# A change to a kernel

A Trainium2 kernel in Tile. Each change is traced through the code before it is run; then its result is given, and at the end why.

## The inputs

From the reference program:

~~~python
D_MODEL = 1024
BATCH = 1
SEQ = 256
DEPTH = 1
HEAD_DIM = 64
RWKV_HEADS = 12
RWKV_WIDTH = RWKV_HEADS * HEAD_DIM
DECAY_LORA = 64
ICLR_LORA = 64
GATE_LORA = 128
ATTN_GROUPS = ((128, 1), (512, 4), (2048, 16))
HEADS_PER_GROUP = 4
ATTN_HEADS = HEADS_PER_GROUP * len(ATTN_GROUPS)
ATTN_WIDTH = ATTN_HEADS * HEAD_DIM
ATTN_OUT_WIDTH = HEADS_PER_GROUP * HEAD_DIM
ATTN_BLOCK = 128
ROPE_THETA = 10000.0
D_FF = -(-8 * D_MODEL // (3 * 256)) * 256
SHIFT_WIDTH = 3 * RWKV_WIDTH + DECAY_LORA + ICLR_LORA + GATE_LORA
IN_WIDTH = SHIFT_WIDTH + 3 * ATTN_WIDTH + 2 * D_MODEL
NORM_EPS = 1e-6
GN_EPS = 64e-5
DEPTH_2 = 2
N_META = 16
BLOCK = 128
N_PAD = BLOCK - N_META
FOX_HEADS = 8
FOX_HEAD_DIM = D_MODEL // 16
FOX_WIDTH = FOX_HEADS * FOX_HEAD_DIM
GLA_HEADS = 4
GLA_WIDTH = D_MODEL // 2
GLA_DV = GLA_WIDTH // GLA_HEADS
GLA_DK = GLA_DV // 2
GLA_KWIDTH = GLA_HEADS * GLA_DK
GLA_GATE_RANK = 16
GLA_GATE_TEMP = 16.0
D_FF_2 = ((8 * D_MODEL // 3 + 127) // 128) * 128
def setup_inputs(seed=0):
    out = dict(first_inputs(seed))
    for name, value in second_inputs(seed + 1).items():
        if name != "x":
            out[name + "_2"] = value
    return out
def setup_inputs(seed=0):
    import zlib
    import numpy as np
    out = dict(_drawn_inputs(seed))
    spreads = {}
    factors = {'w2': 8.0,
     'lnx_b': 4.845,
     'g_gla_out_2': 11.777,
     'g_post_ffn1_2': 3.055,
     'g_pre_ffn2_2': 4.045,
     'g_post_ffn2_2': 5.836,
     'b_f_2': 46.968,
     'g_post_mix_2': 3.161}
    for name, (base, spread) in spreads.items():
        noise = np.random.default_rng([zlib.crc32(name.encode()), seed]).standard_normal(out[name].shape)
        drawn = base * np.exp(spread * noise) if base else spread * noise
        out[name] = __import__('jax').numpy.asarray(drawn.astype(out[name].dtype))
    for name, factor in factors.items():
        out[name] = (out[name] * factor).astype(out[name].dtype)
    return out
~~~

## The kernel

This version passes the check below. Parts that the changes do not touch are left out, as marked.

~~~python
import numpy as np
from contextlib import ExitStack
import concourse.bass as bass
import concourse.tile as tile
from concourse import mybir
from concourse.masks import make_identity
F32 = mybir.dt.float32
F32R = mybir.dt.float32r
AF = mybir.ActivationFunctionType
ALU = mybir.AluOpType
AX = mybir.AxisListType
PSUM = bass.MemoryType.PSUM
P = 128
D = 1024
KT = 8
DFF = 2816
FT = 22
EPS = 1e-6
NM = 16
class Net:
    def __init__(self, tc, I, O):
        self.tc, self.nc, self.I, self.O = tc, tc.nc, I, O
        self.n = 0
        self.set_, self.set_load, self.set_users = None, None, []
        self.bg = None
    def dbg(self, name, ap):
        pass
    def nm(self, s):
        self.n += 1
        return f"{s}_{self.n}"
    def setup(self, ctx):
        tc, nc = self.tc, self.nc
        self.cp = ctx.enter_context(tc.tile_pool(name="const", bufs=1))
        self.wp = ctx.enter_context(tc.tile_pool(name="wts", bufs=1))
        self.gp = ctx.enter_context(tc.tile_pool(name="glob", bufs=1))
        self.pp = ctx.enter_context(tc.tile_pool(name="ps", bufs=1, space=PSUM))
        self.ident = self.cp.tile([P, P], F32, name="ident")
        make_identity(nc, self.ident)
        self.ones = self.cp.tile([P, P], F32, name="ones")
        nc.vector.memset(self.ones, 1.0)
        self.h = self.cp.tile([P, KT, 272], F32, name="h")
        cv = self.cp.tile([P, 3], F32, name="cv")
        self.eps, self.pln2, self.gne = [cv[:, i:i + 1] for i in range(3)]
        for t_, v in ((self.eps, EPS), (self.pln2, float(10.0 * np.log(2.0))), (self.gne, 64e-5)):
            nc.vector.memset(t_, v)
    def ev(self, shape=(P, 272), dt=F32, tag="ev", bufs=8):
        return self.gp.tile(list(shape), dt, tag=tag, name=self.nm(tag), bufs=bufs)
    def big(self, shape, dt=F32):
        return self.sp.tile(list(shape), dt, tag="big", name=self.nm("big"), bufs=7)
    def xt(self, T):
        return self.gp.tile([P, KT, T], F32R, tag="x", name=self.nm("x"), bufs=2)
    def psmm(self, shape=(P, 512)):
        return self.pp.tile(list(shape), F32, tag="mm", name=self.nm("mm"), bufs=4)
    def psx(self, shape=(P, 512)):
        return self.pp.tile(list(shape), F32, tag="px", name=self.nm("px"), bufs=4)
    def wload(self, src, k, c):
        raw = self.wp.tile([P, k, c], F32, tag="raw", name=self.nm("raw"), bufs=3)
        self.nc.sync.dma_start(raw, src)
        return raw
    def wsplit(self, raw, k, c0, c=P):
        hi = self.wp.tile([P, k, c], F32R, tag="whi", name=self.nm("whi"), bufs=4)
        lo = self.wp.tile([P, k, c], F32R, tag="wlo", name=self.nm("wlo"), bufs=4)
        r = raw[:, :, c0:c0 + c]
        self.nc.scalar.activation(hi, r, AF.Copy)
        self.nc.vector.tensor_tensor(lo, r, hi.bitcast(F32), op=ALU.subtract)
        return hi, lo
    def wview(self, w, k0, k, c0, c):
        return w[k0 * P:(k0 + k) * P, c0:c0 + c].rearrange("(k p) n -> p k n", p=P)
    def mm3(self, ps, w, x, ks, first, last, kx0=0, t0=0, T=None):
        hi, lo = w
        n = len(ks)
        for i, k in enumerate(ks):
            xh, xl = x(kx0 + k)
            if T is not None:
                xh, xl = xh[:, t0:t0 + T], xl[:, t0:t0 + T]
            m = self.nc.tensor.matmul
            m(ps, hi[:, k, :], xh, start=first and i == 0, stop=False)
            m(ps, hi[:, k, :], xl, start=False, stop=False)
            m(ps, lo[:, k, :], xh, start=False, stop=last and i == n - 1)
    def load_x(self, x):
        nc = self.nc
        xt = self.gp.tile([P, 2, D], F32, tag="fgb", name="xtok", bufs=1)
        nc.sync.dma_start(xt, x.rearrange("(a p) d -> p a d", p=P))
        for k in range(KT):
            p_ = self.psx((P, 256))
            for a in range(2):
                nc.tensor.transpose(p_[:, a * P:(a + 1) * P], xt[:, a, k * P:(k + 1) * P], self.ident)
            nc.vector.tensor_copy(self.h[:, k, NM:], p_)
    def load_meta(self):
        nc = self.nc
        mt = self.wp.tile([16, D], F32, tag="raw", name="mt", bufs=3)
        nc.gpsimd.dma_start(mt, self.I["meta_tokens_2"])
        p_ = self.psx((P, P))
        for k in range(KT):
            nc.tensor.transpose(p_[:, k * 16:(k + 1) * 16], mt[:, k * P:(k + 1) * P], self.ident[:16, :16])
        nc.vector.tensor_copy(self.h[:, :, :NM], p_.rearrange("p (k t) -> p k t", k=KT))
    def proj(self, w, x, c0, n, T, t0, out):
        m = 0
        while m < n:
            c = min(2, n - m)
            raw = self.wload(self.wview(w, 0, KT, c0 + m * P, c * P), KT, c * P)
            for s in range(c):
                p_ = self.psmm((P, T))
                self.mm3(p_, self.wsplit(raw, KT, s * P), x, range(KT), True, True, t0=t0, T=T)
                out(m + s, p_)
            m += c
            if self.bg is not None:
                next(self.bg, None)
    def rstd(self, ss_ps, T, scale=1.0 / D, bias=None, out=None):
        nc = self.nc
        r = self.gp.tile([P, T], F32, tag="rstd", name=self.nm("rstd"), bufs=2) if out is None else out
        self.act(r, ss_ps, AF.Ln, bias=self.eps if bias is None else bias, scale=scale)
        self.act(r, r, AF.Exp, scale=-0.5)
        return r
    def act(self, out, in_, func, **kw):
        tc, nc = self.tc, self.nc
        name = {AF.Exp: "natural_log_exp_and_others", AF.Ln: "natural_log_exp_and_others",
                AF.Silu: "silu_and_others", AF.Sigmoid: "sigmoid_and_others"}.get(func)
        if name is None:
            assert func == AF.Tanh
            name = self.set_ if self.set_ in ("silu_and_others", "sigmoid_and_others") else "silu_and_others"
        dep = mybir.DependencyInfo(mybir.DependencyClass.NoSync, mybir.DependencyReason.DATA)
        if name != self.set_:
            ld = nc.scalar.preload_act_table_set(name).ins
            for i in self.set_users + ([self.set_load] if self.set_load is not None else []):
                tc.add_manual_dep(ld, i.name, dep, reason="table")
            self.set_, self.set_load, self.set_users = name, ld, []
        i = nc.scalar.activation(out, in_, func, **kw).ins
        tc.add_manual_dep(i, self.set_load.name, dep, reason="table")
        self.set_users.append(i)
    def prenorm(self, h, g, T):
        nc = self.nc
        xh, xl = self.xt(T), self.xt(T)
        acc = self.ev((P, T), tag="acc", bufs=2)
        for k in range(KT):
            self.prenorm_k(h, g, T, k, xh, xl, acc)
        return self.prenorm_end(xh, xl, acc, T)
    def to_next(self, g, h, T, f, row=None):
        nc = self.nc
        st = []
        def after(k):
            if k == 0:
                st.extend([self.xt(T + (2 if row is not None else 0)) for _ in range(2)])
                st.append(self.ev((P, T), tag="acc", bufs=2))
                if row is not None:
                    a, b = [t_[:, :, T:T + 1].rearrange("p k o -> p (k o)") for t_ in st[:2]]
                    nc.scalar.activation(a, row(), AF.Copy)
                    nc.vector.tensor_tensor(b, row(), a.bitcast(F32), op=ALU.subtract)
                    for t_ in st[:2]:
                        nc.gpsimd.memset(t_[:, :, T + 1:].bitcast(F32), 0.0)
            self.prenorm_k(h, g() if callable(g) else g, T, k, *st)
        f(after)
        return self.prenorm_end(*st, T)
    def prenorm_k(self, h, g, T, k, xh, xl, acc):
        nc = self.nc
        nc.scalar.activation(xh[:, k, :T], h[:, k, :], AF.Copy, scale=g[:, k:k + 1])
        nc.vector.scalar_tensor_tensor(xl[:, k, :T], h[:, k, :], g[:, k:k + 1], xh[:, k, :T].bitcast(F32),
                                       op0=ALU.mult, op1=ALU.subtract)
        if k == 0:
            nc.scalar.activation(acc, h[:, k, :], AF.Square)
        else:
            sq = self.ev((P, T))
            nc.scalar.activation(sq, h[:, k, :], AF.Square)
            nc.vector.tensor_add(acc, acc, sq)
    def prenorm_end(self, xh, xl, acc, T):
        ss = self.psx((P, T))
        self.nc.tensor.matmul(ss, self.ones, acc, start=True, stop=True)
        r = self.rstd(ss, T)
        return (lambda k: (xh[:, k, :], xl[:, k, :])), r
    def ffn(self, x, rstd, w_in, w_out, T, g_post, h, after, extra=0):
# ... lines 171 to 201 left out
    def proj_post(self, w, kgs, x, T, g, h, after):
        nc = self.nc
        fg = self.gp.tile([P, KT, T], F32, tag="fgb", name=self.nm("fgb"), bufs=1)
        acc = None
        ss = None
        for cp in range(4):
            raws = [self.wload(self.wview(w, k0, kn, cp * 256, 256), kn, 256) for k0, kn in kgs]
            for s in range(2):
                m = 2 * cp + s
                p_ = self.psmm((P, T))
                for raw, (k0, kn) in zip(raws, kgs):
                    self.mm3(p_, self.wsplit(raw, kn, s * P), x, range(kn), k0 == 0, k0 + kn == kgs[-1][0] + kgs[-1][1], kx0=k0)
                sq = self.ev((P, T), tag="acc", bufs=2) if m == 0 else self.ev((P, T))
                nc.scalar.activation(sq, p_, AF.Square)
                nc.scalar.activation(fg[:, m, :], p_, AF.Copy, scale=g[:, m:m + 1])
                if m == 0:
                    acc = sq
                elif m < KT - 1:
                    nc.vector.tensor_add(acc, acc, sq)
                else:
                    ss = self.psx((P, T))
                    nc.tensor.matmul(ss, self.ones, acc, start=True, stop=False)
                    nc.tensor.matmul(ss, self.ones, sq, start=False, stop=True)
        r = self.rstd(ss, T)
        for k in range(KT):
            t = self.ev((P, T))
            nc.vector.tensor_mul(t, fg[:, k, :], r)
            nc.vector.tensor_add(h[:, k, :], h[:, k, :], t)
            after(k)
    def merge(self, parts, T):
        nc = self.nc
        yh, yl = self.xt(T), self.xt(T)
        for cp in range(4):
            raws = [self.wload(self.wview(w, 0, kn, cp * 256, 256), kn, 256) for w, kn, _, _ in parts]
            for s in range(2):
                m = 2 * cp + s
                ys = []
                for raw, (_, kn, o, gate) in zip(raws, parts):
                    p_ = self.psmm((P, T))
                    self.mm3(p_, self.wsplit(raw, kn, s * P), o, range(kn), True, True)
                    y = self.ev((P, T))
                    nc.vector.scalar_tensor_tensor(y, gate[:, m, :], 1.0, p_, op0=ALU.add, op1=ALU.mult)
                    ys.append(y)
                nc.vector.tensor_add(ys[0], ys[0], ys[1])
                nc.scalar.activation(yh[:, m, :], ys[0], AF.Copy, scale=0.5)
                nc.vector.scalar_tensor_tensor(yl[:, m, :], ys[0], 0.5, yh[:, m, :].bitcast(F32),
                                               op0=ALU.mult, op1=ALU.subtract)
        return lambda k: (yh[:, k, :], yl[:, k, :])
RW = 768
NP = 6
E05 = float(np.exp(-0.5))
def consts1():
    c = {}
    f = np.arange(P)[:, None] % 64
# ... lines 256 to 278 left out
class Block1(Net):
    def start1(self, C):
        nc, cp, I = self.nc, self.cp, self.I
        T = 256
        rows = {}
        tiles = []
# ... lines 285 to 302 left out
        for pr, n in tiles:
            pt = self.psx((P, P))
            nc.tensor.transpose(pt[:, :n], pr[:n, :], self.ident[:n, :n])
            pc = cp.tile([P, n], F32, name=self.nm("pcol"))
# ... lines 307 to 309 left out
        self.sc = cp.tile([P, KT], F32, name="silu_c")
        self.act(self.sc, c1["c"], AF.Silu)
        self.mod = cp.tile([P, 48], F32, name="mod")
        h = self.h[:, :, NM:]
        self.h1 = h
        for _ in self.modulation([0, 4, 1, 5, 2, 6, 3, 7]):
# ... lines 316 to 325 left out
        xn = self.gp.tile([P, KT, T], F32, tag="fgb", name=self.nm("xn"), bufs=1)
        for k in range(KT):
            nc.vector.tensor_mul(xn[:, k, :], h[:, k, :], r)
        g1 = cp.tile([P, KT], F32, name="g1")
        nc.vector.scalar_tensor_tensor(g1, self.mod[:, 8:16], 1.0, c1["g_pre_mix"], op0=ALU.add, op1=ALU.mult)
        xh, xl = self.xt(T), self.xt(T)
        for k in range(KT):
            nc.vector.tensor_scalar(xn[:, k, :], xn[:, k, :], g1[:, k:k + 1], self.mod[:, k:k + 1], op0=ALU.mult, op1=ALU.add)
            nc.scalar.activation(xh[:, k, :], xn[:, k, :], AF.Copy)
            nc.vector.tensor_tensor(xl[:, k, :], xn[:, k, :], xh[:, k, :].bitcast(F32), op=ALU.subtract)
        self.dbg("h", xh.bitcast(F32))
        return lambda k: (xh[:, k, :], xl[:, k, :])
    def modulation(self, cols):
        nc = self.nc
        for c in cols:
            raw = self.wload(self.wview(self.I["w_ada"][0], 0, KT, c * 256, 256), KT, 256)
            ps = self.psmm((P, 256))
            for k in range(KT):
                g = 32 * (k % 4)
                nc.tensor.matmul(ps[g:g + 32, :], self.sc[:, k:k + 1].to_broadcast([P, 32]), raw[:, k, :],
                                 start=k < 4, stop=k >= 4, tile_position=(0, g))
            row = self.ev((P, 256))
            nc.vector.tensor_copy(row, ps)
            pt = self.psmm((P, 2, P))
            for j in range(2):
                nc.tensor.transpose(pt[:, j, :], row[:, j * P:(j + 1) * P], self.ident)
            m = self.mod[:, 2 * c:2 * c + 2]
            nc.vector.tensor_reduce(m, pt[:, :, 0:P:32], axis=AX.X, op=ALU.add)
            nc.vector.tensor_add(m, m, self.c1["b_ada"][:, 2 * c:2 * c + 2])
            yield
    def s3(self, shape=(P, 3, 256), dt=F32):
        return self.mp.tile(list(shape), dt, tag="s3", name=self.nm("s3"), bufs=18)
    def q4(self):
        return self.mp.tile([P, 1056], F32, tag="q4", name=self.nm("q4"), bufs=3)
    def e1(self, shape=(P, 256)):
        return self.mp.tile(list(shape), F32, tag="e1", name=self.nm("e1"), bufs=4)
    def g8(self, n=KT):
        return self.mp.tile([P, n, 256], F32, tag="g8", name=self.nm("g8"), bufs=2)
    def mixer1(self, x, C, ctx_pool, after):
        nc, I = self.nc, self.I
        T = 256
        self.mp = mp = ctx_pool.enter_context(self.tc.tile_pool(name="mix1", bufs=1))
        w = I["w_in"][0]
        one = mp.tile([P, 3 * 256 + 3 * 128 + 5 * 64 + 2 * 32], F32, name="one")
# ... lines 370 to 375 left out
        self.k1 = k
        dilr = self.s3((P, 768))
        nc.gpsimd.dma_start(dilr, C["dil"])
        self.dil = mp.tile([P, 768], F32R, name="dil")
        nc.vector.tensor_copy(self.dil, dilr)
        self.identr1 = mp.tile([P, P], F32R, name="identr1")
        nc.vector.tensor_copy(self.identr1, self.ident)
        lora = self.s3((P, RW))
        nc.gpsimd.dma_start(lora[0:64], I["w2"][0])
        nc.gpsimd.dma_start(lora[64:128], I["a2"][0])
        c1 = self.c1
        omu = mp.tile([P, 20], F32, name="omu")
        nc.vector.tensor_scalar(omu, c1["mu_shift"], -1.0, 1.0, op0=ALU.mult, op1=ALU.add)
        oka = mp.tile([P, 6], F32, name="oka")
        nc.vector.tensor_scalar(oka, c1["k_a"], -1.0, 1.0, op0=ALU.mult, op1=ALU.add)
        def shifted(m, p_, out):
            nc.scalar.activation(out, p_, AF.Copy, scale=omu[:, m:m + 1])
            nc.vector.scalar_tensor_tensor(out[:, 1:], p_[:, :T - 1], c1["mu_shift"][:, m:m + 1], out[:, 1:],
                                           op0=ALU.mult, op1=ALU.add)
        lw = mp.tile([P, 2, T], F32, name="lw")
        self.proj(w, x, 2304, 2, T, 0, lambda m, p_: shifted(18 + m, p_, lw[:, m, :]))
        self.act(lw[0:64, 0, :], lw[0:64, 0, :], AF.Tanh)
        self.act(lw[:, 1, :], lw[:, 1, :], AF.Sigmoid)
        sa = [[self.s3(), self.s3()] for _ in range(2)]
        for i, b in enumerate(("w0", "a0")):
            r = slice(64 * i, 64 * i + 64)
            for p in range(NP):
                z = self.psx((P, T))
                nc.tensor.matmul(z, lora[r, p * P:(p + 1) * P], lw[r, 0, :], start=True, stop=True)
                self.act(sa[p // 3][i][:, p % 3, :], z, AF.Sigmoid, bias=c1[b][:, p:p + 1])
        ys = []
        for hf in range(2):
            sg, aa = sa[hf]
            ops = [self.s3() for _ in range(4)]
            pv, bon = self.s3(), self.s3()
            pc = mp.tile([P, 3, 4], F32, tag="pc", name=self.nm("pc"), bufs=2)
            for p0, n in ((0, 2), (2, 1)):
                pk, pr = {}, {}
                for base, store in ((6, pk), (0, pr), (12, None)):
                    def out(m, p_):
                        t_ = pv[:, p0 + m, :] if store is None else self.e1()
                        shifted(base + 3 * hf + p0 + m, p_, t_)
                        if store is not None:
                            store[p0 + m] = t_
                    self.proj(w, x, (base + 3 * hf + p0) * P, n, T, 0, out)
                for p in range(p0, p0 + n):
                    self.rwkv_prep(p, 3 * hf + p, pk[p], pr[p], pv, sg, aa, *ops, bon, pc, oka)
            ys.append((self.rwkv_chain(*ops, pv, pc, C), bon))
        z = self.rwkv_out(ys, lw[:, 1, :])
        self.bg = self.modulation(range(8, 24))
        ga, gb = self.g8(), self.g8()
        gate = lambda dst, c0: self.proj(w, x, c0, 8, T, 0, lambda m, p_: nc.scalar.activation(dst[:, m, :], p_, AF.Copy))
        gate(ga, 4864)
        aq, ak = [[self.s3(), self.s3()] for _ in range(2)]
        for dst, c0, sc in ((aq, 2560, 0.125), (ak, 3328, 1.0)):
            def out(m, p_):
                q = self.ev((P, T))
                nc.scalar.activation(q, p_, AF.Copy, scale=sc)
                rp = self.psmm((P, T))
                nc.tensor.matmul(rp, k["rot"], q, start=True, stop=True)
                t_ = self.ev((P, T))
                nc.vector.tensor_mul(t_, rp, k["sin"])
                d = dst[m // 3][:, m % 3, :]
                nc.vector.tensor_mul(d, q, k["cos"])
                nc.vector.tensor_add(d, d, t_)
            self.proj(w, x, c0, 6, T, 0, out)
        av = [self.s3((P, RW)) for _ in range(2)]
        vf = [self.ev((P, T)) for _ in range(6)]
        self.proj(w, x, 4096, 6, T, 0, lambda m, p_: nc.scalar.activation(vf[m], p_, AF.Copy))
        for a in range(2):
            for m0, m1 in ((0, 4), (4, 6)):
                p_ = self.psmm()
                for m in range(m0, m1):
                    nc.tensor.transpose(p_[:, (m - m0) * P:(m - m0 + 1) * P], vf[m][:, a * P:(a + 1) * P], self.ident)
                nc.scalar.activation(av[a][:, m0 * P:m1 * P], p_[:, :(m1 - m0) * P], AF.Copy)
        ao = self.dilated(aq, ak, av)
        gate(gb, 5888)
        for _ in self.bg:
            pass
        self.bg = None
        self.dbg("z", self.zz[0][0].bitcast(F32))
        self.dbg("z1", self.zz[1][0].bitcast(F32))
        for m in (ga, gb):
            for kk in range(KT):
                self.act(m[:, kk, :], m[:, kk, :], AF.Tanh, scale=0.5)
        yx = self.merge([(I["w_a"][0], 6, z, ga), (I["w_b"][0], 2, ao, gb)], T)
        cp = self.cp
        gm = cp.tile([P, 3, KT], F32, name="gm")
        mod = self.mod
        nc.vector.tensor_mul(gm[:, 0, :], c1["g_post_mix"], mod[:, 16:24])
        nc.vector.scalar_tensor_tensor(gm[:, 1, :], mod[:, 32:40], 1.0, c1["g_pre_ffn"], op0=ALU.add, op1=ALU.mult)
        nc.vector.tensor_mul(gm[:, 2, :], c1["g_post_ffn"], mod[:, 40:48])
        self.gm = gm
        self.proj_post(I["w_out"][0], [(0, 8)], yx, T, gm[:, 0, :], self.h1, after)
    def rwkv_prep(self, p, pa, pk, pr, pv, sg, aa, kt_, rt_, bt_, kkt, bon, pc, oka):
        nc, c1, k1 = self.nc, self.c1, self.k1
        T = 256
        col = lambda n: c1[n][:, pa:pa + 1]
        cs, cm = self.ev((P, T)), self.ev((P, T))
        nc.vector.tensor_tensor_scan(cs, k1["rst"], sg[:, p, :], 0.0, op0=ALU.mult, op1=ALU.add)
        nc.vector.tensor_sub(cm, cs, sg[:, p, :])
        ep, em = self.ev((P, T)), self.ev((P, T))
        self.act(ep, cs, AF.Exp, scale=-E05)
        self.act(cm, cm, AF.Exp, scale=-E05)
        self.act(em, cs, AF.Exp, scale=E05)
        nc.vector.tensor_copy(pc[:, p, :], ep[:, 63::64])
        nc.vector.tensor_mul(rt_[:, p, :], pr, ep)
        sq = self.ev((P, T))
        nc.scalar.activation(sq, pk, AF.Square, scale=col("k_k"))
        ss = self.psmm((P, T))
        nc.tensor.matmul(ss, k1["bo"], sq, start=True, stop=True)
        nc.vector.tensor_scalar_max(sq, ss, 1e-24)
        self.act(sq, sq, AF.Ln, scale=float(2.0 ** 20))
        self.act(sq, sq, AF.Exp, scale=-0.5, bias=self.pln2)
        nc.vector.scalar_tensor_tensor(sq, pk, col("k_k"), sq, op0=ALU.mult, op1=ALU.mult)
        nc.vector.tensor_mul(kt_[:, p, :], sq, cm)
        nc.vector.tensor_mul(sq, sq, aa[:, p, :])
        nc.vector.tensor_mul(bt_[:, p, :], sq, em)
        k2 = self.ev((P, T))
        nc.vector.tensor_scalar(k2, aa[:, p, :], col("k_a"), oka[:, pa:pa + 1], op0=ALU.mult, op1=ALU.add)
        nc.vector.tensor_mul(k2, k2, pk)
        nc.vector.tensor_mul(kkt[:, p, :], k2, em)
        nc.vector.scalar_tensor_tensor(k2, pr, col("r_k"), k2, op0=ALU.mult, op1=ALU.mult)
        bs = self.psmm((P, T))
        nc.tensor.matmul(bs, k1["bo"], k2, start=True, stop=True)
        nc.vector.tensor_mul(bon[:, p, :], bs, pv[:, p, :])
    def rwkv_chain(self, kt_, rt_, bt_, kkt, pv, pc, C):
        nc, k1, mp = self.nc, self.k1, self.mp
        NB, NH, NP = 12, 6, 3
        rows = [slice(0, 64), slice(64, 128)]
        blk = lambda t_, h, b: t_[rows[h], b // 4, (b % 4) * 64:(b % 4) * 64 + 64]
        bc = lambda m, n: m.unsqueeze(1).to_broadcast([P, n, m.shape[1]])
        mm = nc.tensor.matmul
        an = self.s3((P, NB, 64))
        a32 = self.q4()[:, :1024].rearrange("p (a b) -> p a b", a=32)
        nc.gpsimd.memset(a32[:, NB:, :], 0.0)
        for b0 in range(0, NB, NH):
            ps = self.psx((P, NH, 64))
            for b in range(NH):
                for h in range(2):
                    mm(ps[rows[h], b, :], blk(kt_, h, b0 + b), blk(bt_, h, b0 + b), start=True, stop=True)
            nc.vector.tensor_tensor(an[:, b0:b0 + NH, :], ps, bc(k1["mA"], NH), op=ALU.mult)
        q32 = [slice(32 * q, 32 * q + 32) for q in range(4)]
        for q in range(4):
            o = 32 * (q % 2)
            nc.scalar.activation(a32[q32[q], :NB, :], an[q32[q], :, o:o + 32], AF.Copy)
        l = self.q4()
        nc.vector.transpose(l[:, :1024], a32.rearrange("p a b -> p b a"))
# ... lines 524 to 533 left out
        xa, xt = [self.q4()[:, :1024].rearrange("p (b j) -> p b j", b=32) for i in range(2)]
# ... lines 535 to 537 left out
        g32 = self.mp.tile([P, NB, 32], F32, tag="g32", name=self.nm("g32"), bufs=1)
# ... lines 539 to 543 left out
        for b0 in range(0, NB, NH):
# ... lines 545 to 552 left out
            for b in range(b0, b0 + NH):
                for i, (lh, rh) in enumerate(((g32, xa), (xa, g32))):
                    for q in range(4):
                        mm(ps[q32[q], i, b - b0, :], lh[q32[q], b, :], rh[q32[q], b, :], start=True, stop=True,
                           tile_position=(32 * q, 32 * q))
            for i in range(2):
                for q in range(4):
                    o = 32 * (q % 2)
                    nc.scalar.activation(x64[i][q32[q], b0:b0 + NH, o:o + 32], ps[q32[q], i], AF.Copy)
        g64 = self.s3((P, NB, 64))
        nc.gpsimd.tensor_copy(g64, bc(k1["eye64"], NB))
        tt = self.s3((P, NB, 64))
        for b0 in range(0, NB, NH):
            ps = self.psx((P, NH, 64))
# ... lines 567 to 569 left out
            nc.vector.copy_predicated(g64[:, b0:b0 + NH, :], bc(k1["m32"].bitcast(u32), NH), ps)
            ps = self.psx((P, NH, 64))
            for b in range(b0, b0 + NH):
                for h in range(2):
                    mm(ps[rows[h], b - b0, :], x64[0][rows[h], b, :], g64[rows[h], b, :], start=True, stop=True)
            nc.scalar.activation(tt[:, b0:b0 + NH, :], ps, AF.Copy)
        y = self.s3()
        S = None
        H2 = [(p, h) for p in range(NP) for h in range(2)]
        for c in range(4):
            B = lambda t_, p, h: blk(t_, h, 4 * p + c)
            tok = self.s3((P, 4, NP, 64))
            kv = self.s3((P, 4, NP, 64))
            akt, bbt, bkt, btok = [tok[:, i] for i in range(4)]
            ktok, vtok, R, U = [kv[:, i] for i in range(4)]
            for dst, lh, rh, m in ((akt, kkt, kt_, "mK"), (bbt, bt_, rt_, "mB"), (bkt, kkt, rt_, "mB")):
                ps = self.psx((P, NP, 64))
                for p, h in H2:
                    mm(ps[rows[h], p, :], B(lh, p, h), B(rh, p, h), start=True, stop=True)
                nc.vector.tensor_tensor(dst, ps, bc(k1[m], NP), op=ALU.mult)
            for dst, src in ((vtok, pv), (btok, bt_), (ktok, kkt)):
                ps = self.psx((P, NP, 64))
                for p, h in H2:
                    mm(ps[rows[h], p, :], B(src, p, h), self.ident[rows[h], rows[h]], start=True, stop=True)
                nc.scalar.activation(dst, ps, AF.Copy)
            ps = self.psx((P, NP, 64))
            for p, h in H2:
# ... lines 597 to 604 left out
            if c < 3:
                ps = self.psx((P, NP, 64))
                for p, h in H2:
                    mm(ps[rows[h], p, :], ktok[rows[h], p, :], vtok[rows[h], p, :], start=True, stop=False)
                    mm(ps[rows[h], p, :], btok[rows[h], p, :], U[rows[h], p, :], start=False, stop=True)
                S2 = mp.tile([P, NP, 64], F32, tag="S", name=self.nm("S"), bufs=2)
                if c:
                    nc.vector.tensor_add(S2, S, ps)
                    src = S2
                else:
                    src = ps
                nc.vector.tensor_tensor(S2, src, pc[:, :, c:c + 1].to_broadcast([P, NP, 64]), op=ALU.mult)
            ps = self.psx((P, NP, 64))
            for p, h in H2:
                mm(ps[rows[h], p, :], vtok[rows[h], p, :], bkt[rows[h], p, :], start=True, stop=False)
                if c:
                    mm(ps[rows[h], p, :], S[rows[h], p, :], B(rt_, p, h), start=False, stop=False)
                mm(ps[rows[h], p, :], U[rows[h], p, :], bbt[rows[h], p, :], start=False, stop=True)
            nc.scalar.activation(y[:, :, c * 64:(c + 1) * 64], ps, AF.Copy)
            if c < 3:
                S = S2
        return y
    def rwkv_out(self, ys, sgate):
        nc, c1, k1 = self.nc, self.c1, self.k1
        T = 256
        g2 = self.s3((P, RW))
        nc.gpsimd.dma_start(g2, self.I["g2"][0])
        zz = [(self.s3((P, 3, T), F32R), self.s3((P, 3, T), F32R)) for _ in range(2)]
        self.zz = zz
        for p in range(NP):
            y, bon = ys[p // 3]
            zh, zl = zz[p // 3]
            q = p % 3
            col = lambda n: c1[n][:, p:p + 1]
            d = self.psx((P, T))
            nc.tensor.matmul(d, k1["cen"], y[:, q, :], start=True, stop=True)
            sq = self.ev((P, T))
            nc.scalar.activation(sq, d, AF.Square)
            ss = self.psx((P, T))
            nc.tensor.matmul(ss, k1["bo"], sq, start=True, stop=True)
            r = self.ev((P, T))
            self.rstd(ss, T, scale=1.0 / 64.0, bias=self.gne, out=r)
            nc.vector.tensor_mul(r, r, d)
            nc.vector.tensor_scalar(r, r, col("lnx_w"), col("lnx_b"), op0=ALU.mult, op1=ALU.add)
            nc.vector.tensor_add(r, r, bon[:, q, :])
            g = self.psx((P, T))
            nc.tensor.matmul(g, g2[:, p * P:(p + 1) * P], sgate, start=True, stop=True)
            nc.vector.tensor_mul(r, r, g)
            nc.scalar.activation(zh[:, q, :], r, AF.Copy)
            nc.vector.tensor_tensor(zl[:, q, :], r, zh[:, q, :].bitcast(F32), op=ALU.subtract)
        return lambda k: (zz[k // 3][0][:, k % 3, :], zz[k // 3][1][:, k % 3, :])
    def dilated(self, aq, ak, av):
        nc = self.nc
        rows = [slice(0, 64), slice(64, 128)]
        ao = [self.s3((P, 2, 256), F32R) for _ in range(2)]
        self.ao = ao
        mm = nc.tensor.matmul
        o = None
        for s in range(4):
            r = rows[s % 2]
            m = lambda g: 2 * g + s // 2
            A, B, Cc = self.psx(), self.psx(), self.psx()
            for t_, c0, g, q, n, mc in ((A, 0, 0, 1, 256, 0), (A, 256, 1, 1, 256, 256), (B, 0, 2, 1, 256, 512),
                                        (Cc, 0, 0, 0, 128, 128), (Cc, 128, 1, 0, 128, 384), (Cc, 256, 2, 0, 128, 640)):
                mm(t_[:, c0:c0 + n], aq[m(g) // 3][r, m(g) % 3, q * P:(q + 1) * P], ak[m(g) // 3][r, m(g) % 3, :n], start=True, stop=False)
                mm(t_[:, c0:c0 + n], self.identr1, self.dil[:, mc:mc + n], start=False, stop=True)
            st = self.mp.tile([P, 10], F32, tag="dst", name=self.nm("dst"), bufs=2)
            nc.vector.tensor_reduce(st[:, 0:1], A, axis=AX.X, op=ALU.max, negate=True)
            nc.vector.tensor_reduce(st[:, 1:2], B[:, :256], axis=AX.X, op=ALU.max, negate=True)
            nc.vector.tensor_reduce(st[:, 2:3], Cc[:, :384], axis=AX.X, op=ALU.max, negate=True)
            nc.vector.tensor_tensor(st[:, 0:1], st[:, 0:1], st[:, 1:2], op=ALU.min)
            pr, pr0 = self.s3((P, 768)), self.s3((P, 384))
            for i, (t_, b, n, dst) in enumerate(((A, 0, 512, pr[:, :512]), (B, 0, 256, pr[:, 512:]), (Cc, 2, 384, pr0))):
                self.act(dst, t_[:, :n], AF.Exp, bias=st[:, b:b + 1], accum_out=st[:, 3 + i:4 + i])
            nc.vector.tensor_add(st[:, 6:7], st[:, 3:4], st[:, 4:5])
            nc.vector.tensor_copy(st[:, 7:8], st[:, 5:6])
            nc.vector.reciprocal(st[:, 8:10], st[:, 6:8])
            nc.vector.tensor_scalar_mul(pr, pr, st[:, 8:9])
            nc.vector.tensor_scalar_mul(pr0, pr0, st[:, 9:10])
            if s % 2 == 0:
                o = self.psx((P, 256))
            for g in range(3):
                pt = self.psx((P, 384))
                nc.tensor.transpose(pt[:, 0:128], pr0[:, g * P:(g + 1) * P], self.ident)
                nc.tensor.transpose(pt[:, 128:256], pr[:, g * 256:g * 256 + P], self.ident)
                nc.tensor.transpose(pt[:, 256:384], pr[:, g * 256 + P:(g + 1) * 256], self.ident)
                pts = self.s3((P, 384))
                if g == 1:
                    nc.vector.tensor_copy(pts, pt)
                else:
                    nc.scalar.activation(pts, pt, AF.Copy)
                c = slice((4 * g + s) * 64, (4 * g + s) * 64 + 64)
                mm(o[r, :], av[0][:, c], pts[:, 0:256], start=g == 0, stop=False, skip_group_check=True)
                mm(o[r, P:], av[1][:, c], pts[:, 256:384], start=False, stop=g == 2, skip_group_check=True)
            if s % 2:
                nc.scalar.activation(ao[0][:, s // 2, :], o, AF.Copy)
                nc.vector.tensor_tensor(ao[1][:, s // 2, :], o, ao[0][:, s // 2, :].bitcast(F32), op=ALU.subtract)
        return lambda k: (ao[0][:, k, :], ao[1][:, k, :])
# ... lines 703 to 710 left out
    mm = np.zeros((P, 16))
# ... lines 712 to 722 left out
class Block2(Net):
    def setup2(self, ctx, C):
        nc, I = self.nc, self.I
        T = 272
        self.sp = cp = ctx.enter_context(self.tc.tile_pool(name="work", bufs=1))
        msk = self.gt((P, 416))
        nc.gpsimd.dma_start(msk, C["foxmask"])
        self.foxmask = cp.tile([P, 416], F32R, name="foxmask")
        nc.vector.tensor_copy(self.foxmask, msk)
        self.ident_r = cp.tile([P, P], F32R, name="ident_r")
        nc.vector.tensor_copy(self.ident_r, self.ident)
        self.foxmeta = cp.tile([P, 16], F32, name="foxmeta")
        nc.gpsimd.dma_start(self.foxmeta, C["foxmeta"])
        self.sel = cp.tile([P, 8], F32, name="sel")
        nc.gpsimd.dma_start(self.sel, C["sel"])
        self.glamask = cp.tile([P, 5, P], F32, name="glamask")
# ... lines 739 to 751 left out
        self.pcol = cp.tile([P, n], F32, name="pcol2")
        nc.vector.tensor_copy(self.pcol, pt[:, :n])
        self.col = {k: self.pcol[:, a:a + m] for k, (a, m) in self.col.items()}
        for w in ("g_post_ffn1_2", "g_post_ffn2_2"):
            for l in range(2):
                g = cp.tile([P, KT], F32, name=f"{w}_{l}h")
                nc.vector.tensor_scalar_mul(g, self.col[w, l], 0.5)
                self.col[w, l] = g
        self.bf = cp.tile([P, 2], F32, name="bf")
# ... lines 761 to 763 left out
        self.wal = cp.tile([P, 2, 256], F32, name="wal")
        nc.gpsimd.dma_start(self.wal[32:48], I["w_alpha_up_2"].rearrange("l r n -> r l n"))
    def block2(self, x, r):
        T = 272
        h, c = self.h, self.col
        for l in range(2):
            I = self.I
# ... lines 771 to 784 left out
    def tok_major(self, vf, vt, vm):
        nc = self.nc
        for a in range(3):
            p_ = self.psx()
            n = 16 if a == 2 else P
            lo = 0 if a == 2 else 16 + a * P
            for k in range(4):
                nc.tensor.transpose(p_[:n, k * P:(k + 1) * P], vf[k][:, lo:lo + n], self.ident)
            nc.scalar.activation(vm if a == 2 else vt[:, a, :], p_[:n], AF.Copy)
    def mixer(self, x, rstd, l, q0, hq, after):
        nc, sp = self.nc, self.sp
        T = 272
        Tq = T - q0
        rq = rstd[:, q0:]
        w = self.I["w_in_2"][l]
        rawz = self.wp.tile([P, KT, P], F32, tag="raw", name=self.nm("raw"), bufs=3)
# ... lines 801 to 803 left out
        p_ = self.psmm((P, T))
        self.mm3(p_, self.wsplit(rawz, KT, 0), x, range(KT), True, True)
        fg = sp.tile([P, T], F32, tag="fg", name=self.nm("fg"), bufs=1)
        nc.vector.tensor_mul(fg, p_, rstd)
        ncum = sp.tile([P, T], F32, tag="ncum", name=self.nm("ncum"), bufs=1)
# ... lines 809 to 826 left out
        for nmv, c0 in (("gv", 2056), ("fv", 1024)):
# ... lines 828 to 830 left out
            m_ = sp.tile([16, 512], F32, tag=nmv + "m", name=self.nm(nmv), bufs=1)
# ... lines 832 to 841 left out
        gr = sp.tile([P, 4, Tq], F32, tag="gr", name=self.nm("gr"), bufs=1)
        self.proj(w, x, 2584, 4, Tq, q0, lambda m, p_: nc.vector.tensor_mul(gr[:, m, :], p_, rq))
        ma, mb = self.big([P, KT, Tq]), self.big([P, KT, Tq])
        of = self.fox(fq, fk, vt["fv"], ncum, q0)
        self.proj(w, x, 3096, 8, Tq, q0, lambda m, p_: nc.vector.tensor_mul(ma[:, m, :], p_, rq))
        self.proj(w, x, 4120, 8, Tq, q0, lambda m, p_: nc.vector.tensor_mul(mb[:, m, :], p_, rq))
        self.dbg(f"fox{l}", of.bitcast(F32))
        self.dbg(f"att{l}", att[0][0]); self.dbg(f"atb{l}", att[0][1]); self.dbg(f"at0{l}", att[1][0])
        rg, oraw = self.gla_out(att, vt["gv"], q0)
        self.act(gr, gr, AF.Silu)
        og = self.big([P, 8, Tq], F32R)
        for h in range(4):
            nc.vector.tensor_mul(oraw[h], oraw[h], rg[h])
            nc.vector.scalar_tensor_tensor(oraw[h], oraw[h], self.col["g_gla_out_2", l][:, h:h + 1], gr[:, h, :],
                                           op0=ALU.mult, op1=ALU.mult)
            nc.scalar.activation(og[:, h, :], oraw[h], AF.Copy)
            nc.vector.tensor_tensor(og[:, 4 + h, :], oraw[h], og[:, h, :].bitcast(F32), op=ALU.subtract)
        self.dbg(f"gla{l}", og.bitcast(F32))
        for m in (ma, mb):
            for k in range(KT):
                self.act(m[:, k, :], m[:, k, :], AF.Tanh, scale=0.5)
        y = self.merge([(w_, 4, (lambda k, o=o: (o[:, k, :], o[:, 4 + k, :])), g_) for w_, o, g_ in
                        ((self.I["w_fox_o_2"][l], of, ma), (self.I["w_gla_o_2"][l], og, mb))], Tq)
        self.proj_post(self.I["w_out_2"][l], [(0, 8)], y, Tq,
                       self.col["g_post_mix_2", l], hq, after)
    def logsig(self, z, bias, n, T, shape):
        nc = self.nc
        zb = self.gt(shape)
        a = self.gt(shape)
        for p in range(n):
            src, d = (z[p], zb[:, p]) if n > 1 else (z, zb)
            nc.scalar.activation(d, src, AF.Identity, bias=bias[p])
        nc.scalar.activation(a, zb, AF.Abs)
        self.act(a, a, AF.Exp, scale=-1.0)
        self.act(a, a, AF.Ln, bias=1.0)
        nc.vector.scalar_tensor_tensor(zb, zb, 0.0, a, op0=ALU.min, op1=ALU.subtract)
        return zb
    def gt(self, shape, dt=F32):
        return self.sp.tile(list(shape), dt, tag="gt", name=self.nm("gt"), bufs=4)
    def gla_att(self, gq, gk, cb, q0):
        nc, sp = self.nc, self.sp
        T = 272
        S = 1.0 / 16.0
        a4 = self.big([P, 8 * T])
        att = [a4[:, e * 768:(e + 1) * 768].rearrange("p (a b c) -> p a b c", a=2, b=3) for e in range(2)]
        at0 = [a4[:16, 1536:1536 + 2 * T].rearrange("p (a t) -> p a t", a=2),
               sp.tile([16, 2, T], F32, tag="at01", name=self.nm("at01"), bufs=1)]
# ... lines 889 to 908 left out
        def mm(out, e, kh, qh, p, s0, sn, t0, tn):
            nc.tensor.matmul(out, kh[rows[e], p, s0:s0 + sn], qh[rows[e], p, t0:t0 + tn], start=True, stop=True)
# ... lines 911 to 913 left out
        def blocks(ps, qh, kh, i):
            for e in range(2):
                for p in range(2):
                    for a in range(2):
                        b = NM + a * P
                        mm(ps[e][:, p, a, :], e, kh, qh, p, b, P, b, P)
                    if meta:
                        mm(meta[e][:, p, i, :], e, kh, qh, p, 0, 16, 0, 16)
        def merge(ps, i):
            for e in range(2):
                dst = att[e][:, :, 0:3:2, :]
                msk = self.glamask[:, i, :].unsqueeze(1).unsqueeze(1)
                if i == 0:
                    nc.vector.tensor_tensor(dst, ps[e], msk.to_broadcast([P, 2, 2, P]), op=ALU.mult)
                else:
                    nc.vector.copy_predicated(dst, msk.bitcast(mybir.dt.uint32).to_broadcast([P, 2, 2, P]), ps[e])
        qh, kh = level(128, False)
        ps = [self.psx((P, 2, P)) for e in range(2)]
# ... lines 932 to 947 left out
        ps = [self.psx((P, 2, 2, P)) for e in range(2)]
# ... lines 949 to 975 left out
    def gla_out(self, att, v, q0):
        nc = self.nc
        T = 272
        Tq = T - q0
        at, at0 = att
# ... lines 981 to 999 left out
    def fox(self, fq, fk, v, ncum, q0):
        nc, sp = self.nc, self.sp
        T = 272
        vt, vm = v
        of = self.big([P, 8, T - q0], F32R)
        pm = sp.tile([16, 8, 16], F32, tag="pm", name=self.nm("pm"), bufs=1)
        rows = [slice(0, 64), slice(64, 128)]
        sel = lambda h, n: self.sel[rows[h % 2], h:h + 1].to_broadcast([64, n])
        if not q0:
            ps = [self.psx((16, 4, 16)) for e in range(2)]
            sm = sp.tile([16, 4, 2, 16], F32, tag="sm", name=self.nm("sm"), bufs=1)
# ... lines 1011 to 1017 left out
            mx = sp.tile([16, 8], F32, tag="smx", name=self.nm("smx"), bufs=2)
# ... lines 1019 to 1021 left out
            mx = sp.tile([16, 8], F32, tag="smx", name=self.nm("smx"), bufs=2)
# ... lines 1023 to 1029 left out
        for p in range(4):
            o = self.psx((P, T))
            for e in range(2):
# ... lines 1033 to 1040 left out
                st = sp.tile([P, 6], F32, tag="st", name=self.nm("st"), bufs=3)
# ... lines 1042 to 1068 left out
class Kernel(Block1, Block2):
    def run(self, ctx, C, out):
        nc, I = self.nc, self.I
        T = 256
# ... lines 1073 to 1090 left out
_INS = """x c w_ada b_ada g_pre_mix g_post_mix w_in mu_shift w0 w2 a0 a2 g2 k_k k_a r_k lnx_w lnx_b w_a w_b w_out
# ... lines 1092 to 1094 left out
def kernel(**inputs):
# ... lines 1096 to 1098 left out
    arrays, I, C = {}, {}, {}
# ... lines 1100 to 1103 left out
    for name, a in arrays.items():
        ap = nc.dram_tensor(name, a.shape, mybir.dt.from_np(a.dtype), kind="ExternalInput").ap()
# ... lines 1106 to 1109 left out
    out = nc.dram_tensor("out_0", (256, D), F32, kind="ExternalOutput").ap()
# ... lines 1111 to 1116 left out
~~~

## The check

Each version is built for the chip and then run in the instruction-level simulator with its race detector on. The run must end, and the outputs must be finite and agree with the reference within bounds. A version can fail by a data race, a semaphore race, a deadlock, NaN or inf, wrong values, a read of memory that it has not written, or a refusal by the build. The simulator fills memory that was never written with NaN and refuses most reads of bytes that still belong to an earlier tile. Tile gives a tile its slot at its first write; tiles of one tag take their slots in the order in which the code first writes them, while other ready work may be reordered; a deadlock over slots is found when the kernel is built.

## Change 1, to the kernel above

~~~diff
--- before.py
+++ after.py
@@ -23,6 +23,8 @@
         self.n = 0
         self.set_, self.set_load, self.set_users = None, None, []
         self.bg = None
+        self.behind = None
+        self.nosync = mybir.DependencyInfo(mybir.DependencyClass.NoSync, mybir.DependencyReason.DATA)
     def dbg(self, name, ap):
         pass
     def nm(self, s):
@@ -74,7 +76,9 @@
             if T is not None:
                 xh, xl = xh[:, t0:t0 + T], xl[:, t0:t0 + T]
             m = self.nc.tensor.matmul
-            m(ps, hi[:, k, :], xh, start=first and i == 0, stop=False)
+            f = m(ps, hi[:, k, :], xh, start=first and i == 0, stop=False).ins
+            if i == 0 and self.behind is not None:
+                self.tc.add_manual_dep(f, self.behind.name, self.nosync, reason="order")
             m(ps, hi[:, k, :], xl, start=False, stop=False)
             m(ps, lo[:, k, :], xh, start=False, stop=last and i == n - 1)
     def load_x(self, x):
@@ -119,14 +123,13 @@
         if name is None:
             assert func == AF.Tanh
             name = self.set_ if self.set_ in ("silu_and_others", "sigmoid_and_others") else "silu_and_others"
-        dep = mybir.DependencyInfo(mybir.DependencyClass.NoSync, mybir.DependencyReason.DATA)
         if name != self.set_:
             ld = nc.scalar.preload_act_table_set(name).ins
             for i in self.set_users + ([self.set_load] if self.set_load is not None else []):
-                tc.add_manual_dep(ld, i.name, dep, reason="table")
+                tc.add_manual_dep(ld, i.name, self.nosync, reason="table")
             self.set_, self.set_load, self.set_users = name, ld, []
         i = nc.scalar.activation(out, in_, func, **kw).ins
-        tc.add_manual_dep(i, self.set_load.name, dep, reason="table")
+        tc.add_manual_dep(i, self.set_load.name, self.nosync, reason="table")
         self.set_users.append(i)
     def prenorm(self, h, g, T):
         nc = self.nc
@@ -228,19 +231,20 @@
             nc.vector.tensor_mul(t, fg[:, k, :], r)
             nc.vector.tensor_add(h[:, k, :], h[:, k, :], t)
             after(k)
-    def merge(self, parts, T):
+    def merge(self, parts, T, gates):
         nc = self.nc
         yh, yl = self.xt(T), self.xt(T)
         for cp in range(4):
-            raws = [self.wload(self.wview(w, 0, kn, cp * 256, 256), kn, 256) for w, kn, _, _ in parts]
+            gt = gates(cp)
+            raws = [self.wload(self.wview(w, 0, kn, cp * 256, 256), kn, 256) for w, kn, _ in parts]
             for s in range(2):
                 m = 2 * cp + s
                 ys = []
-                for raw, (_, kn, o, gate) in zip(raws, parts):
+                for raw, (_, kn, o), gate in zip(raws, parts, gt):
                     p_ = self.psmm((P, T))
                     self.mm3(p_, self.wsplit(raw, kn, s * P), o, range(kn), True, True)
                     y = self.ev((P, T))
-                    nc.vector.scalar_tensor_tensor(y, gate[:, m, :], 1.0, p_, op0=ALU.add, op1=ALU.mult)
+                    nc.vector.scalar_tensor_tensor(y, gate[s], 1.0, p_, op0=ALU.add, op1=ALU.mult)
                     ys.append(y)
                 nc.vector.tensor_add(ys[0], ys[0], ys[1])
                 nc.scalar.activation(yh[:, m, :], ys[0], AF.Copy, scale=0.5)
@@ -354,13 +358,11 @@
             nc.vector.tensor_add(m, m, self.c1["b_ada"][:, 2 * c:2 * c + 2])
             yield
     def s3(self, shape=(P, 3, 256), dt=F32):
-        return self.mp.tile(list(shape), dt, tag="s3", name=self.nm("s3"), bufs=18)
+        return self.mp.tile(list(shape), dt, tag="s3", name=self.nm("s3"), bufs=23)
     def q4(self):
         return self.mp.tile([P, 1056], F32, tag="q4", name=self.nm("q4"), bufs=3)
     def e1(self, shape=(P, 256)):
         return self.mp.tile(list(shape), F32, tag="e1", name=self.nm("e1"), bufs=4)
-    def g8(self, n=KT):
-        return self.mp.tile([P, n, 256], F32, tag="g8", name=self.nm("g8"), bufs=2)
     def mixer1(self, x, C, ctx_pool, after):
         nc, I = self.nc, self.I
         T = 256
@@ -404,7 +406,10 @@
                 nc.tensor.matmul(z, lora[r, p * P:(p + 1) * P], lw[r, 0, :], start=True, stop=True)
                 self.act(sa[p // 3][i][:, p % 3, :], z, AF.Sigmoid, bias=c1[b][:, p:p + 1])
         ys = []
+        yy = self.gp.tile([P, 2 * RW], F32, tag="fgb", name="yy", bufs=1)
         for hf in range(2):
+            if hf:
+                self.bg = self.modulation(range(8, 24))
             sg, aa = sa[hf]
             ops = [self.s3() for _ in range(4)]
             pv, bon = self.s3(), self.s3()
@@ -420,12 +425,9 @@
                     self.proj(w, x, (base + 3 * hf + p0) * P, n, T, 0, out)
                 for p in range(p0, p0 + n):
                     self.rwkv_prep(p, 3 * hf + p, pk[p], pr[p], pv, sg, aa, *ops, bon, pc, oka)
-            ys.append((self.rwkv_chain(*ops, pv, pc, C), bon))
-        z = self.rwkv_out(ys, lw[:, 1, :])
-        self.bg = self.modulation(range(8, 24))
-        ga, gb = self.g8(), self.g8()
-        gate = lambda dst, c0: self.proj(w, x, c0, 8, T, 0, lambda m, p_: nc.scalar.activation(dst[:, m, :], p_, AF.Copy))
-        gate(ga, 4864)
+            y = yy[:, hf * RW:(hf + 1) * RW].rearrange("p (a t) -> p a t", a=3)
+            self.rwkv_chain(*ops, pv, pc, C, y)
+            ys.append((y, bon))
         aq, ak = [[self.s3(), self.s3()] for _ in range(2)]
         for dst, c0, sc in ((aq, 2560, 0.125), (ak, 3328, 1.0)):
             def out(m, p_):
@@ -448,17 +450,26 @@
                 for m in range(m0, m1):
                     nc.tensor.transpose(p_[:, (m - m0) * P:(m - m0 + 1) * P], vf[m][:, a * P:(a + 1) * P], self.ident)
                 nc.scalar.activation(av[a][:, m0 * P:m1 * P], p_[:, :(m1 - m0) * P], AF.Copy)
-        ao = self.dilated(aq, ak, av)
-        gate(gb, 5888)
         for _ in self.bg:
             pass
         self.bg = None
+        z = self.rwkv_out(ys, lw[:, 1, :])
+        ao = self.dilated(aq, ak, av)
         self.dbg("z", self.zz[0][0].bitcast(F32))
         self.dbg("z1", self.zz[1][0].bitcast(F32))
-        for m in (ga, gb):
-            for kk in range(KT):
-                self.act(m[:, kk, :], m[:, kk, :], AF.Tanh, scale=0.5)
-        yx = self.merge([(I["w_a"][0], 6, z, ga), (I["w_b"][0], 2, ao, gb)], T)
+        def gates(cp):
+            r = [[], []]
+            if cp == 0:
+                self.behind = self.set_users[-1]
+            for i, c0 in enumerate((4864, 5888)):
+                def out(m, p_):
+                    g = self.ev((P, T))
+                    self.act(g, p_, AF.Tanh, scale=0.5)
+                    r[i].append(g)
+                self.proj(w, x, c0 + cp * 256, 2, T, 0, out)
+            self.behind = None
+            return r
+        yx = self.merge([(I["w_a"][0], 6, z), (I["w_b"][0], 2, ao)], T, gates)
         cp = self.cp
         gm = cp.tile([P, 3, KT], F32, name="gm")
         mod = self.mod
@@ -499,7 +510,7 @@
         bs = self.psmm((P, T))
         nc.tensor.matmul(bs, k1["bo"], k2, start=True, stop=True)
         nc.vector.tensor_mul(bon[:, p, :], bs, pv[:, p, :])
-    def rwkv_chain(self, kt_, rt_, bt_, kkt, pv, pc, C):
+    def rwkv_chain(self, kt_, rt_, bt_, kkt, pv, pc, C, y):
         nc, k1, mp = self.nc, self.k1, self.mp
         NB, NH, NP = 12, 6, 3
         rows = [slice(0, 64), slice(64, 128)]
@@ -573,7 +584,6 @@
                 for h in range(2):
                     mm(ps[rows[h], b - b0, :], x64[0][rows[h], b, :], g64[rows[h], b, :], start=True, stop=True)
             nc.scalar.activation(tt[:, b0:b0 + NH, :], ps, AF.Copy)
-        y = self.s3()
         S = None
         H2 = [(p, h) for p in range(NP) for h in range(2)]
         for c in range(4):
@@ -623,7 +633,6 @@
             nc.scalar.activation(y[:, :, c * 64:(c + 1) * 64], ps, AF.Copy)
             if c < 3:
                 S = S2
-        return y
     def rwkv_out(self, ys, sgate):
         nc, c1, k1 = self.nc, self.c1, self.k1
         T = 256
@@ -860,8 +869,9 @@
         for m in (ma, mb):
             for k in range(KT):
                 self.act(m[:, k, :], m[:, k, :], AF.Tanh, scale=0.5)
-        y = self.merge([(w_, 4, (lambda k, o=o: (o[:, k, :], o[:, 4 + k, :])), g_) for w_, o, g_ in
-                        ((self.I["w_fox_o_2"][l], of, ma), (self.I["w_gla_o_2"][l], og, mb))], Tq)
+        y = self.merge([(w_, 4, (lambda k, o=o: (o[:, k, :], o[:, 4 + k, :]))) for w_, o in
+                        ((self.I["w_fox_o_2"][l], of), (self.I["w_gla_o_2"][l], og))], Tq,
+                       lambda cp: [[g[:, 2 * cp + s, :] for s in range(2)] for g in (ma, mb)])
         self.proj_post(self.I["w_out_2"][l], [(0, 8)], y, Tq,
                        self.col["g_post_mix_2", l], hq, after)
     def logsig(self, z, bias, n, T, shape):
~~~

### Trace

1. The hunks in order.
- `__init__`: adds `behind` and `nosync`.
- `mm3`: the first matmul of a call may get a NoSync edge to `behind`.
- `act`: uses the shared `nosync` object.
- `merge`: takes `gates`; calls `gates(cp)` inside the `cp` loop. Tags: `x`, `ev`, `raw`, `whi`/`wlo`, `mm`.
- `s3`: 18 to 23 slots. `g8`: removed.
- `mixer1`: `yy` [128, 1536] in tag `fgb`; `bg` starts at `hf == 1`; `rwkv_out` moves behind the attention projections.
- `mixer1` gates: per-`cp` projections from `x` into `ev` tiles with Tanh straight from PSUM.
- `rwkv_chain`: writes a passed `y`.
- `Block2.mixer`: gate tiles `ma`, `mb` go through a lambda.

2. Space. `g8` freed 2 × 8 × 256 × 4 = 16384 bytes. `s3` gains 5 × 3072 = 15360. `yy` is 6144 bytes in a tag that already holds 8192-byte tiles. The sum shrinks by 1024 bytes.

3. Does `yy` clash with its `fgb` neighbours? The earlier tile is `xn`, last read by the `xh`/`xl` lines of `start1`. The next is `fg` in `proj_post`, first written after `rwkv_out` has read `y`. With one slot, the order xn, yy, fg has each predecessor's readers free of the successor. Chunk c writes columns 64c to 64c+63 of all three planes, so all 256 columns are written for both halves. It closes.

4. Does moving `bg` leave steps or columns unfilled? `modulation(range(8, 24))` has 16 steps. In hf=1 there are six `proj` calls of one raw load each, so 6 steps; q and k give 3+3, v gives 3: 15. The `for _ in self.bg` drain takes the last. `mod` columns 16 to 47 are then written before `gm`. During the v projection `vf` holds 6 `ev` slots and `row` one more: 7 of 8. It closes.

5. `s3` after the move: two `bon`, `aq`/`ak` 4, `av` 2, `g2` 1, `zz` 4, `ao` 2 make 15, and one head of `dilated` adds `pr`, `pr0` and three `pts`: 20 of 23. In `rwkv_chain` some lines are left out, but the printed demand falls by the removed `y`, and slots rise. It closes.

6. Can the `behind` edge form a cycle? `self.set_users[-1]` is the last Exp of `dilated`, s=3. The held matmuls are the gate projections of cp=0, which nothing in `dilated` needs as data. Their `mm` tiles come after all `mm` tiles of earlier code, and `dilated` uses `px`. No cycle is visible. The edge is an ordering hint, and real data still flows through Tile's own waits.

7. Operands. `self.act(g, p_, AF.Tanh, scale=0.5)` reads PSUM on ScalarE and writes fp32 SBUF, which is legal. `gate[s]` is [128, 256] fp32. In Block2, `g[:, 2 * cp + s, :]` matches the former `gate[:, m, :]`. The tanh values come from q = p/2 as before, without the copy. These close.

8. The `x` tag. `xt` has `bufs=2`. The tiles `xh`, `xl` from `start1` fill both slots, and `mixer1` projects from `x`; previously every projection preceded `merge`, so `yh`, `yl` took the slots afterwards. Now `merge` writes
`nc.scalar.activation(yh[:, m, :], ys[0], AF.Copy, scale=0.5)`
at cp=0, m=0, while `gates(1)`, `gates(2)` and `gates(3)` still run `self.proj(w, x, c0 + cp * 256, ...)` on the old `x`. `run` and part of `mixer1` are left out; the printed `start1` return names `xh`, `xl`, and no printed line copies them elsewhere.
Question: can `yh` get a slot? Only after every accessor of `xh` or of `xl`, the matmuls of `gates(3)` included. So the first `yh` write must wait for matmuls written three iterations later. That alone is not a cycle, since ready work may be reordered. Can those matmuls overtake?

9. Count `ev` (8 slots, in code order) with the `yh` write held.
- cp=0: `gates(0)` takes 4. m=0 takes two `y`, whose `scalar_tensor_tensor` free both gates of s=0, then `tensor_add(ys[0], ys[0], ys[1])` frees `ys[1]`. `ys[0]` is held, since the `yh` activation reads it. m=1 does the same. Held: 2.
- cp=1: `gates(1)` takes 4: 6 held. m=2 takes two: 8, then falls to 5 (`ys[0]` of m=0,1,2 plus two gates). m=3 takes two: 7, then falls to 4, the four `ys[0]`.
- cp=2: `gates(2)` takes 4: 8 held. m=4 needs a `y` for its first branch. Every slot is held: four `ys[0]` wait for the `yh` writes, four gates wait for `y` of m=4 and m=5. None is free.

10. Can `gates(3)` run its matmuls ahead of the blocked `y`, leaving only its `ev` outputs unwritten? Those matmuls need `mm` PSUM tiles, 4 slots taken in code order. The merge products of m=4 (two) and m=5 (two) come first. Their only reader is the blocked `scalar_tensor_tensor`. They fill all four `mm` slots, so the first `gates(3)` product has none. The matmuls of `gates(3)` cannot start, `xh` and `xl` are not released, `yh` is not written, `ys[0]` is not released, and the `y` of m=4 has no slot. The circle is closed.

11. Does any other schedule break it? Tag order is fixed by the code, so `gates(3)` tiles cannot be taken before those of m=4 in either tag. The dependence of `yh` on two slots of `x` is unconditional. Only a third `x` slot would change the count, and `xt` still prints `bufs=2`.

12. Block2: its gates read `ma`, `mb` from the `big` tag, computed before `merge`, so its `x` is already free there. Only Block1 is affected.

13. Weighing. Space, `yy`, `bg`, `s3`, operand legality and the NoSync edge close. The one fault is the slot circle over `x`, `ev` and `mm` in Block1's `merge`. It does not depend on timing and would be met while the kernel is built, before any value can be wrong. The forecast is a deadlock found at build.

Verdict before the run: it deadlocks (chance of passing: 4 in 100).

### Result

The version deadlocked.

~~~text
DeadlockException: Deadlock detected!
Tile x_667_4023 (needed by I-4197, InstActivation from kernel.py::250) is waiting for a slot of tag 'x' of pool 'glob' (bufs=2); all of that tag's slots are held by x_61_330, x_62_331.
Tile ev_764_4609 (needed by I-4610, InstTensorScalarPtr from kernel.py::247) is waiting for a slot of tag 'ev' of pool 'glob' (bufs=8); all of that tag's slots are held by ev_692_4181, ev_700_4222, ev_728_4395, ev_736_4436, ev_745_4485, ev_749_4516, ev_754_4549, ev_758_4580.
Tile mm_778_4670 (needed by I-4675, InstMatmult from kernel.py::79) is waiting for a slot of tag 'mm' of pool 'ps' (bufs=4); all of that tag's slots are held by mm_761_4586, mm_765_4611, mm_769_4627, mm_773_4652.
Tile whi_798_4801 (needed by I-4803, InstActivation from kernel.py::66) is waiting for a slot of tag 'whi' of pool 'wts' (bufs=4); all of that tag's slots are held by whi_779_4671, whi_783_4702, whi_788_4735, whi_792_4766.
Tile raw_823_4954 (needed by I-4955, InstDMACopy from kernel.py::60) is waiting for a slot of tag 'raw' of pool 'wts' (bufs=3); all of that tag's slots are held by raw_795_4796, raw_796_4798, raw_814_4887.
If the tiles on a line above must be live at the same time, raise bufs= for their tag or give some of them another tag.
  line 1121, in kernel: with tile.TileContext(nc) as tc:
~~~

## Trying a fix

Steps 8 to 10 found it: x_61_330 and x_62_331 are `xh`, `xl`; x_667_4023 is `yh`; the eight `ev` and four `mm` holders match. Block1's output needs tiles outside tag `x`; six `s3` slots cost no space.

~~~diff
--- before.py
+++ after.py
@@ -232,7 +232,9 @@
             nc.vector.tensor_add(h[:, k, :], h[:, k, :], t)
             after(k)
-    def merge(self, parts, T, gates):
-        nc = self.nc
-        yh, yl = self.xt(T), self.xt(T)
+    def merge(self, parts, T, gates, dst=None):
+        nc = self.nc
+        if dst is None:
+            yh, yl = self.xt(T), self.xt(T)
+            dst = lambda k: (yh[:, k, :], yl[:, k, :])
         for cp in range(4):
             gt = gates(cp)
@@ -248,8 +250,9 @@
                     ys.append(y)
                 nc.vector.tensor_add(ys[0], ys[0], ys[1])
-                nc.scalar.activation(yh[:, m, :], ys[0], AF.Copy, scale=0.5)
-                nc.vector.scalar_tensor_tensor(yl[:, m, :], ys[0], 0.5, yh[:, m, :].bitcast(F32),
+                dh, dl = dst(m)
+                nc.scalar.activation(dh, ys[0], AF.Copy, scale=0.5)
+                nc.vector.scalar_tensor_tensor(dl, ys[0], 0.5, dh.bitcast(F32),
                                                op0=ALU.mult, op1=ALU.subtract)
-        return lambda k: (yh[:, k, :], yl[:, k, :])
+        return dst
 RW = 768
 NP = 6
@@ -470,5 +473,7 @@
             self.behind = None
             return r
-        yx = self.merge([(I["w_a"][0], 6, z), (I["w_b"][0], 2, ao)], T, gates)
+        yt = [[self.s3(dt=F32R) for _ in range(3)] for _ in range(2)]
+        yx = self.merge([(I["w_a"][0], 6, z), (I["w_b"][0], 2, ao)], T, gates,
+                        lambda k: (yt[0][k // 3][:, k % 3, :], yt[1][k // 3][:, k % 3, :]))
         cp = self.cp
         gm = cp.tile([P, 3, KT], F32, name="gm")
~~~

The `yh` and `yl` writes no longer wait for the readers of `xh` and `xl`, so each `ys[0]` frees its `ev` slot. At the merge `zz` holds 4 `s3` slots, `ao` 2 and the new tiles 6: 12 of 23. No tag grows, and `proj_post` reads the tiles inside `mixer1`. Block2 keeps its tiles. The remaining risk is a fault that the early deadlock hid, such as the cross-engine `behind` edge; it looks small. Chance of passing: 88 in 100.

The patched version passed the check.

The run confirms that the circle over `x`, `ev` and `mm` is gone and that no second fault was hidden behind it; the patched version was not run on a chip. The patch cures the fault and adds no order. It gives up six `s3` slots during the merge. By the slot counts alone, "Block1's output needs tiles outside tag `x`" is too strong: `bufs=4` in `xt` would also break the circle, at the price of two more `x` slots. That was not built, and by the printed tile sizes SBUF has no room for them unless another tag shrinks.

## Why change 1 failed

Rule: a tile gets its slot at its first write, and the slot becomes free only after the last access, read or write, to the tile that holds it. That access must therefore not need anything which waits for the write. In the kernel before the change, `gate(ga, 4864)` and `gate(gb, 5888)` finished projecting from `x` before `merge`, which protected the same `xt` calls.

On a chip. The build stops while the instructions are being ordered, so no program exists and nothing reaches a chip.

The trace in hindsight. The forecast was right, and for the real cause. Step 8 decided it by tying the first `yh` write to the release of `x`; the counts of steps 9 and 10 hold. Step 11 is false in "Only a third `x` slot would change the count": with three slots `yh` gets one, but `yl` still waits and also reads `ys[0]`, so `ev` stays at eight; two more are needed, four in all. Its "Only" is false as well: by the count of step 9, ten `ev` slots would let both `y` of m=4 and of m=5 be written, which frees the `mm` slots for `gates(3)` and then `x`. Step 5 leaned partly on left-out lines of `rwkv_chain`. Step 8 left open whether `x` is copied in left-out lines; the message naming `x_61_330` and `x_62_331` as holders settles it. The patched version keeps the `yy`, `bg` and `behind` changes of steps 3, 4 and 6 and passes, so nothing there fails the check, though no run tested them alone.

To carry over. When a projection is moved into a loop that also writes new tiles of the tag its input sits in, and no slot of that tag is spare, check that the input's last reader can run without the first such write, counting the held slots of every tag in between, trip by trip.
